# A change to a kernel

A Trainium2 kernel in raw Bass. Each change is traced through the code before it is run; then its result is given, and at the end why.

## The inputs

From the reference program:

~~~python
D_MODEL = 1024
BATCH = 1
SEQ = 256
DEPTH = 2
HEAD_DIM = 64
N_SB_HEADS = 12
SB_WIDTH = N_SB_HEADS * HEAD_DIM
N_MEM_HEADS = 4
MEM_WIDTH = N_MEM_HEADS * HEAD_DIM
MEM_TOKENS = 256
MIX_WIDTH = SB_WIDTH + MEM_WIDTH
POOL_WINDOWS = (2, 4, 8, 16)
N_POOL_GROUPS = len(POOL_WINDOWS)
POOL_WIDTH = SB_WIDTH
POOL_GROUP = POOL_WIDTH // N_POOL_GROUPS
D_FF = -(-8 * D_MODEL // (3 * 256)) * 256
SB_BLOCK = 128
N_A_LAYERS = DEPTH // 2
N_B_LAYERS = DEPTH - N_A_LAYERS
EPS = 1e-6
DEPTH_2 = 1
N_HEADS_A = 8
N_IDX_HEADS = 8
IDX_DIM = 32
TOPK_TOKENS = 256
N_HEADS_B = 8
N_KV_GROUPS_B = 2
HEADS_PER_GROUP = N_HEADS_B // N_KV_GROUPS_B
CMP_BLOCK = 32
CMP_STRIDE = 16
CMP_HIDDEN = 128
SLC_BLOCK = 64
N_SLC_BLOCKS = 16
WINDOW = 512
FORCED_SCORE = 1.0e4
N_BUCKETS = 32
MAX_DISTANCE = 128
D_FF_2 = 4 * D_MODEL
Q_BLOCK_A = 128
Q_BLOCK_B = 64
W_QA = N_HEADS_A * HEAD_DIM
W_KA = HEAD_DIM
W_VA = HEAD_DIM
W_QI = N_IDX_HEADS * IDX_DIM
W_KI = IDX_DIM
W_WI = N_IDX_HEADS
def setup_inputs(seed=0):
    out = dict(first_inputs(seed))
    for name, value in second_inputs(seed + 1).items():
        if name != "x":
            out[name + "_2"] = value
    return out
def setup_inputs(seed=0):
    import zlib
    import numpy as np
    out = dict(_drawn_inputs(seed))
    spreads = {}
    factors = {'mem_norm': 8.0,
     'kv_norm': 2.841,
     'b_norm_mix': 4.897,
     'norm_mix_2': 3.283,
     'cmp_pe_k_2': 8.0,
     'cmp_pe_v_2': 3.078,
     'norm_mlp_2': 3.141,
     'norm_final_2': 2.727}
    for name, (base, spread) in spreads.items():
        noise = np.random.default_rng([zlib.crc32(name.encode()), seed]).standard_normal(out[name].shape)
        drawn = base * np.exp(spread * noise) if base else spread * noise
        out[name] = __import__('jax').numpy.asarray(drawn.astype(out[name].dtype))
    for name, factor in factors.items():
        out[name] = (out[name] * factor).astype(out[name].dtype)
    return out
~~~

## The kernel

This version passes the check below. Parts that the changes do not touch are left out, as marked.

~~~python
from contextlib import ExitStack
import numpy as np
import concourse.bass as bass
from concourse import mybir
S = 256
D = 1024
P = 128
KC = D // P
FF1 = 2816
FF2 = 4096
SB = 768
HD = 64
UNIT = 2048
NRAW = 4
# ... lines 15 to 19 left out
C_QA, C_KA, C_VA, C_QI, C_KI, C_WI, C_QB, C_KVB, C_GB = 0, 512, 576, 640, 896, 928, 936, 1448, 2216
C_KC, C_VC, C_KS, C_VS, C_KW, C_VW = (C_KVB + 128 * n for n in range(6))
# ... lines 22 to 26 left out
U0, G0, EMPTIED_BY, PAIR = {}, {}, [], []
_u = 0
for _n, _c, _g, _e in JOBS:
    U0[_n], G0[_n] = _u, len(EMPTIED_BY)
# ... lines 31 to 40 left out
NORMS = ["a_mix", "mem", "a_ffn", "b_mix", "b_ffn", "final1", "mix2", "mlp2", "final2"]
NORM = {n: i for i, n in enumerate(NORMS)}
SET = {n: i for i, n in enumerate(["a_mix", "mem", "a_ffn", "b_mix", "b_ffn", "mix2", "branches", "mlp2"])}
# ... lines 44 to 46 left out
def build(nc, A):
# ... lines 48 to 50 left out
    with ctx:
        def sem(name):
            return ctx.enter_context(nc.semaphore(name))
# ... lines 54 to 60 left out
        w_lo = place("w_lo", NRAW * UNIT, f32r)
        raw = place("raw", NRAW * UNIT, at=0)
        w_hi = place("w_hi", NRAW * UNIT, f32r)
        x_sb = place("x_sb", 2 * D)
# ... lines 65 to 76 left out
        xn = place("xn", 2 * D)
# ... lines 78 to 88 left out
        gates = place("gates", 2 * 2 * D, at=r2)
        mlp_a = place("mlp_a", 2 * 1024, at=r2)
        mlp_b = place("mlp_b", 2 * 1024, at=work_b)
        gfin = place("gfin", D, at=work_b)
# ... lines 93 to 99 left out
        projA = over("projA", 2 * D)
        memx = over("memx", 2 * D)
# ... lines 102 to 113 left out
        qB = over("qB", 2 * D)
# ... lines 115 to 120 left out
        sb_neg_r = place("sb_neg_r", 384, f32r, at=cur["at"])
        cur["at"] += 384
        memPB = over("memPB", 4 * 512)
        cur["at"] = r1
        strip = over("strip", 16 * 384)
        front = over("front", 2 * W_FRONT)
        TT = over("TT", 16 * S)
        prob = over("prob", 3 * 384)
# ... lines 129 to 134 stand in the diff
                                                                  "pool_loaded", "out_stored"))
        s_tabp, s_tab, s_tabd, s_strip = sem("table_product"), sem("table_copied"), sem("table_stored"), sem("strips_loaded")
        s_gamT, s_gam = sem("gamma_transposed"), sem("gamma_copied")
        s_ssq, s_rst, s_half, s_sig = sem("squares_summed"), sem("rms_inverted"), sem("half_multiplied"), sem("gates_ready")
        s_tp, s_nhi, s_nlo = sem("normed_transposed"), sem("normed_hi"), sem("normed_lo")
        s_dve, s_act = sem("dve_chain"), sem("act_chain")
        s_gfin, s_tin, s_sbc = sem("final_gamma_loaded"), sem("table_inputs_loaded"), sem("sb_consts_loaded")
        s_pool, s_poolc, s_grp = sem("pooled"), sem("pooled_copied"), sem("grouped")
        s_ghi, s_glo = sem("grouped_hi"), sem("grouped_lo")
        s_qk, s_qkc = sem("qk_transposed"), sem("qk_copied")
        s_lg, s_m, s_e, s_p = sem("logits"), sem("row_max"), sem("exps"), sem("probs")
        s_pt, s_ptc, s_pv = sem("probs_transposed"), sem("probsT_copied"), sem("values_mixed")
        s_ohi, s_olo = sem("pair_hi"), sem("pair_lo")
        s_z, s_abs, s_sbe, s_sbl, s_tri, s_wt, s_sbpv = (sem(n) for n in ("sb_scores", "sb_negated", "sb_log1p",
            "sb_softplus", "sb_summed", "sb_weights", "sb_mixed"))
        s_neg, s_qkd, s_ptd = sem("sb_mask_rounded"), sem("qk_copied_dve"), sem("probsT_copied_dve")
        s_sg, s_hb, s_ht, s_hhi, s_hlo = (sem(n) for n in ("gate_act", "hidden", "hidden_transposed",
                                                         "hidden_hi", "hidden_lo"))
        s_x2p, s_x2h, s_x2, s_gel, s_cmpp, s_cmpc = (sem(n) for n in ("cmp_tokens", "cmp_hi", "cmp_lo",
            "cmp_gelu", "cmp_kv", "cmp_kv_copied"))
        s_uarg, s_tanh = sem("gelu_arg"), sem("gelu_tanh")
        s_clg, s_clm, s_cex, s_cp, s_cpt, s_cptc = (sem(n) for n in ("cmp_logits", "cmp_shifted", "cmp_exps",
            "cmp_probs", "cmp_probsT", "cmp_probsT_copied"))
        s_gb, s_ix, s_rl, s_ac = (sem(n) for n in ("head_gates", "index_products", "index_relu",
                                                       "index_summed"))
        s_mx = sem("branches_mixed")
        s_sel = sem("selection_ready")
        s_idr = sem("identity_rounded")
        s_fin = sem("final_rows")
        s_ind = sem("cmp_inputs_loaded")
        s_gm = sem("gated_product")
        s_peT, s_pec, s_x2t = sem("embeddings_transposed"), sem("embeddings_copied"), sem("cmp_tokens_transposed")
        def tok(t, cols, T):
            return t[:, T * cols:(T + 1) * cols]
# ... lines 169 to 176 left out
        def ring(t, u):
            return t[:, (u % NRAW) * UNIT:(u % NRAW + 1) * UNIT]
# ... lines 179 to 202 left out
        def mem_probsT(h, lo=0, hi=512):
            return (pb, pt)[h // 2][:, 512 * (h % 2) + lo:512 * (h % 2) + hi]
        def sb_half(t, p, e, lo=0, hi=384):
            return t[:, 768 * (p % 2) + 384 * e + lo:768 * (p % 2) + 384 * e + hi]
        block = ctx.enter_context(nc.Block())
        PASSES = ((0, 0), (0, 1), (1, 0))
        @block.sync
# ... lines 210 to 217 stand in the diff
                sp.dma_start(ring(raw, us)[:, 0:n], src).then_inc(s_raw[us % NRAW], 16)
            def job(name, lo=0, hi=None):
                for j in range(lo, hi or dict((n, c) for n, c, _, _ in JOBS)[name]):
                    load(U0[name] + j, 0, A[name][j * P:(j + 1) * P, :])
            def job_loop(name, lo, n):
# ... lines 223 to 229 stand in the diff
            sp.dma_start(poolM[:, :], A["pool"]).then_inc(s_pin, 16)
            sp.dma_start(wgrp[0:96, :].rearrange("p (c n) -> p c n", c=8),
                         A["a_w_group"].rearrange("g (c p) n -> p (g c) n", p=96)).then_inc(s_pin, 16)
            sp.dma_start(relb[0:32, :], A["rel_bias_2"]).then_inc(s_tin, 16)
            sp.dma_start(onehot[0:33, :], A["onehot"]).then_inc(s_tin, 16)
            for name in ("mem_a", "mem_b", "a_out"):
                job(name)
            sp.dma_start(sbc[:, :], A["sb_consts"]).then_inc(s_sbc, 16)
            job("a_gu", 0, 2)
            job_loop("a_gu", 2, 5)
            for name in ("a_down", "kv", "q", "b_out"):
                job(name)
            job("b_gu", 0, 2)
            job_loop("b_gu", 2, 5)
            for name in ("b_down", "front"):
                job(name)
            load(U0["front_rest"], 0, A["front_rest"], 8 * 192)
            for name in ("cmp", "gates", "branch_a", "branch_b", "out2"):
                job(name)
            job_loop("up2", 0, 4)
            job_loop("down2", 0, 4)
            for T in range(2):
                sp.wait_ge(s_fin, T + 2)
                sp.dma_start(A["out"][T * P:(T + 1) * P, :], tok(xn, D, T)).then_inc(s_out, 16)
            sp.wait_ge(s_out, 32)
        @block.gpsimd
        def _(pool):
            pool.wait_ge(s_tab, 1)
            pool.dma_start(A["table"], stage[0:16, 0:512]).then_inc(s_tabd, 16)
            pool.wait_ge(s_mm, U0["b_down"] + 1)
            pool.dma_start(gfin[:, :], A["final_norm"].partition_broadcast(P)).then_inc(s_gfin, 16)
            pool.wait_ge(s_mm, U0["b_down"] + 11)
            pool.wait_ge(s_tabd, 16)
            pool.dma_start(strip[:, :].rearrange("p (h c) -> p h c", h=16),
                           bass.AP(A["table"].tensor, 0, [[1, P], [512, 16], [1, 384]])).then_inc(s_strip, 16)
            pool.dma_start(caus[:, :], A["causal"]).then_inc(s_strip, 16)
            for n, kv in enumerate(("k", "v")):
                pool.dma_start(per[16 * n:16 * n + 16, :], A[f"cmp_pe_{kv}_2"].rearrange("(j r) d -> j (r d)", r=2))\
                    .then_inc(s_ind, 16)
                pool.dma_start(w2[:, HD * n:HD * n + HD], A[f"cmp_w2_{kv}_2"]).then_inc(s_ind, 16)
            pool.wait_ge(s_mm, U0["down2"] + 1)
            pool.dma_start(gfin[:, :], A["norm_final_2"].partition_broadcast(P)).then_inc(s_gfin, 16)
        @block.scalar
        def _(act):
            A_ = nc.scalar.activation
# ... lines 275 to 279 left out
            def split_hi(us, i=0, n=UNIT):
                act.wait_ge(s_raw[us % NRAW], 16 * (us // NRAW + 1) + 16 * i)
                if not (isinstance(i, int) and us + 4 * i < NRAW):
                    act.wait_ge(s_mm, 4 * i + us - NRAW + 1)
                A_(ring(w_hi, us)[:, 0:n], ring(raw, us)[:, 0:n], ACT.Copy).then_inc(s_hi, 1)
            def split_job(name, n):
                for j in range(n):
                    split_hi(U0[name] + j)
            def squares(name, src, nb):
                for T in range(2):
                    ins = A_(tok(xn, D, T)[:, 512 * nb:512 * nb + 512], tok(src, D, T)[:, 512 * nb:512 * nb + 512],
                             ACT.Square, accum_out=ssq[:, 2 * nb + T:2 * nb + T + 1])
                if nb:
                    ins.then_inc(s_ssq, 1)
            def transposed_hi(k, dsts, banks):
                for r in banks:
                    act.wait_ge(s_tp, 4 * k + r + 1)
                    for j in range(2):
                        for g, hi in dsts:
                            c = 2 * r + j
                            src = bank(4 + r, S * j, S * j + S)
                            if g is None:
                                ins = A_(ch(hi, c), src, ACT.Copy)
                            else:
                                ins = A_(ch(hi, c), src, ACT.Copy, scale=gam[:, g + c:g + c + 1])
                    ins.then_inc(s_nhi, 1)
            def enter_norm(norm, prev, set_, dsts, following):
                split_hi(U0[following])
                split_hi(U0[following] + 1)
                transposed_hi(SET[set_], dsts, (0, 1))
                act.wait_ge(s_gdve, emptied(G0[prev], "dve"))
                squares(norm, x_sb, 0)
                transposed_hi(SET[set_], dsts, (2, 3))
                act.wait_ge(s_gdve, emptied(G0[prev] + 1, "dve"))
                squares(norm, x_sb, 1)
            def mem_exps(stage, h):
                act.wait_ge(s_m, A0[stage] + h + 1)
                for T in range(2):
                    ins = A_(mem_probs(stage, h, S * T, S * T + S), bank(MEM_L[h // 2] + h % 2, S * T, S * T + S), ACT.Exp,
                             bias=m_max[h][:, T:T + 1], accum_out=m_sum[h][:, T:T + 1])
                ins.then_inc(s_e, 1)
            def mem_copy(stage, p):
                act.wait_ge(s_pt, A0[stage] + 2 * p + 1)
                A_(mem_probsT(2 * p), bank(MEM_T[p]), ACT.Copy).then_inc(s_ptc, 1)
            def mem_hi(stage, p):
                pair_hi((O0[stage] + p, 6 + p), s_pv, A0[stage] + 2 * p + 2)
            def pair_hi(end, sem_, val):
                o, c = end
                act.wait_ge(sem_, val)
                A_(ch(m_hi, c), bank(OB + o % 2, 0, S), ACT.Copy).then_inc(s_ohi, 1)
            act.wait_ge(s_cst, 32)
            A_(ident_r[:, :], ident[:, :], ACT.Copy).then_inc(s_idr, 1)
            act.wait_ge(s_gamT, 1)
            A_(gam[:, 0:NGROW], bank(0, 0, NGROW), ACT.Copy).then_inc(s_gam, 1)
            act.wait_ge(s_gam, 1)
            def presplit(name):
                for j in range(2):
                    split_hi(U0[name] + j)
            def rest(name, n):
                for j in range(2, n):
                    split_hi(U0[name] + j)
            def empty_group(g, view, norm, func=ACT.Copy, hi=512):
                act.wait_ge(s_rst, NORM["mix2" if norm == "front" else norm] + 1)
                for T in range(2):
                    ins = A_(view[:, T], bank(2 * PAIR[g] + T, 0, hi), func, scale=rst[norm][:, T:T + 1])
                ins.then_inc(s_gact, 1)
            def both(t, cols, lo, n=512):
# ... lines 347 to 357 stand in the diff
            split_hi(U0["in"] + 2)
            transposed_hi(k_m, to_m, (1,))
            split_hi(U0["in"] + 3)
            transposed_hi(k_m, to_m, (2,))
            split_hi(U0["mem_a"])
            transposed_hi(k_m, to_m, (3,))
            def empty_wide(name, dst, units, norm, then):
                act.wait_ge(s_mm, U0[name] + units)
                empty_group(G0[name], both(dst, D, 0), norm)
                split_hi(then)
                empty_group(G0[name] + 1, both(dst, D, 512), norm)
            empty_wide("in", projA, 4, "a_mix", U0["mem_a"] + 1)
# ... lines 370 to 376 left out
            for r in range(4):
                act.wait_ge(s_pool, r + 1)
                A_(poolT[0:96, 512 * r:512 * r + 512], ps[0:96, 4 + r, :], ACT.Copy).then_inc(s_poolc, 1)
# ... lines 380 to 382 left out
            for c in range(6):
                act.wait_ge(s_grp, c + 1)
                g = 8 * len(GAMMAS) + c
                A_(ch(m_hi, c), bank(c % 4, 0, S), ACT.Copy, scale=gam[:, g:g + 1]).then_inc(s_ghi, 1)
            def q_copy(k, dst, b, scale):
                act.wait_ge(s_qk, k + 1)
                A_(dst, bank(b), ACT.Copy, scale=scale).then_inc(s_qkc, 1)
            act.wait_ge(s_tabp, 1)
            A_(stage[0:16, 0:512], ps[0:16, 6, 0:512], ACT.Copy).then_inc(s_tab, 1)
# ... lines 392 to 402 left out
            def gated_act(name, done, norm):
                act.wait_ge(s_rst, NORM[norm] + 1)
                def body(bs, i, last=False, final=False):
                    b_of = bs + 2 * i
                    if not last:
                        for q in range(1 if final else 2):
                            split_hi(U0[name] + 2 * bs + 2 + q, i)
# ... lines 410 to 412 left out
                        for T in range(2):
                            g0 = 1024 * (bs % 2) + 256 * T
                            ins = A_(mlp_a[:, g0:g0 + 256], bank(2 * PAIR[G0[name] + bs] + T, 0, 256), ACT.Sigmoid,
                                     scale=rst[norm][:, T:T + 1])
                        ins.then_inc(s_sg, 1)
                        if final:
                            split_hi(U0[name] + 2 * bs + 3)
                    if last or not isinstance(b_of, int) or b_of >= 1:
                        b = bs - 1
                        act.wait_ge(s_ht, done + b + 1 + 2 * i)
                        A_(h_hi[:, bass.ds(512 * b + 1024 * i, 512)], bank(4 + b % 2), ACT.Copy).then_inc(s_hhi, 1)
# ... lines 424 to 434 left out
            for j in range(2, 10):
                split_hi(U0["a_down"] + j)
            split_hi(U0["a_down"] + 10)
            enter_norm("b_mix", "a_down", "b_mix", [(GCOL["kv_norm"], a_hi), (GCOL["b_norm_mix"], m_hi)], "kv")
            for b in range(3):
                split_hi(U0["kv"] + 2 * b + 2)
                if b < 2:
                    split_hi(U0["kv"] + 2 * b + 3)
                act.wait_ge(s_mm, U0["kv"] + 2 * b + 2)
                empty_group(G0["kv"] + b, both(kvB, 2 * SB, 512 * b), "b_mix")
            split_hi(U0["q"] + 1)
# ... lines 446 to 449 left out
            split_hi(U0["b_out"])
            split_hi(U0["b_out"] + 1)
            act.wait_ge(s_half, HALF["q"] + 1)
            empty_group(G0["q"], both(qB, D, 0), "b_mix")
            act.preload_act_table_set("natural_log_exp_and_others")
            act.wait_ge(s_sbc, 16)
            A_(sb_neg_r[:, :], sb_neg, ACT.Copy).then_inc(s_neg, 1)
            q_copy(6, ch(qTB, 0, 2), 4, HD ** -0.5)
            act.wait_ge(s_mm, U0["q"] + 4)
            empty_group(G0["q"] + 1, both(qB, D, 512), "b_mix")
            def sb_softplus(p):
                powered = []
                for e in range(2):
# ... lines 463 to 465 left out
                    A_(v, v, ACT.Exp).then_inc(s_act, 1)
                    powered.append(chain[0])
                for e in range(2):
                    act.wait_ge(s_act, powered[e])
                    v = sb_half(sbE, p, e)
                    A_(v, v, ACT.Ln, bias=1.0).then_inc(s_sbe, 1)
            def sb_weights(p):
# ... lines 473 to 475 left out
                A_(sbW[:, 768 * (p % 2):768 * (p % 2) + 768].rearrange("p (z n) -> p z n", z=2),
# ... lines 477 to 507 left out
            for b in range(5):
                us = U0["front"] + 2 * b + 2
# ... lines 510 to 517 left out
                act.wait_ge(s_mm, min(us, U0["cmp"]))
# ... lines 519 to 521 left out
            A_(gb.rearrange("p (t n) -> p t n", t=2), both(front, W_FRONT, C_GB, 24), ACT.Sigmoid).then_inc(s_gb, 1)
            act.preload_act_table(ACT.Exp)
            act.wait_ge(s_peT, 1)
            A_(peT, bank(6, 0, 32), ACT.Copy).then_inc(s_pec, 1)
            act.wait_ge(s_x2p, 1)
            A_(x2h, pb[:, 0:960], ACT.Copy).then_inc(s_x2h, 1)
# ... lines 528 to 530 left out
            def index_relu(h):
# ... lines 532 to 534 left out
                A_(pt[:, 512 * (h % 2):512 * (h % 2) + 512], bank(L0 + h % 2), ACT.Relu).then_inc(s_rl, 1)
# ... lines 536 to 538 left out
            A_(gth, ga2, ACT.Tanh).then_inc(s_tanh, 1)
# ... lines 540 to 543 left out
            A_(vcmp, bank(7, 0, 128), ACT.Copy).then_inc(s_cmpc, 1)
# ... lines 545 to 550 left out
            A_(pc_v, pc_v, ACT.Exp).then_inc(s_cex, 1)
            split_hi(U0["gates"] + 2)
            act.wait_ge(s_cpt, 1)
            A_(pct[:, :], bank(7), ACT.Copy).then_inc(s_cptc, 1)
# ... lines 555 to 557 left out
            for i in range(n + 5):
# ... lines 559 to 568 left out
                if 2 <= i < n + 2:
# ... lines 570 to 572 left out
                    A_(pt[:, 512 * (a % 2):512 * (a % 2) + 384], bank(TB + a % 2, 0, 384), ACT.Copy).then_inc(s_ptc, 1)
# ... lines 574 to 578 left out
            for n in range(2):
                v = both(gates, 2 * D, D * n, D)
                A_(v, v, ACT.Sigmoid).then_inc(s_sig, 1)
# ... lines 582 to 589 left out
            def up2(bs, i, last=False, final=False):
                b_of = bs + 2 * i
                if not last:
                    for q in range(1 if final else 2):
                        split_hi(U0["up2"] + 2 * bs + 2 + q, i)
# ... lines 595 to 597 left out
                    for T in range(2):
                        r0 = 1024 * (bs % 2) + 512 * T
                        ins = A_(mlp_a[:, r0:r0 + 512], bank(2 * PAIR[G0["up2"] + bs] + T), ACT.Relu,
                                 scale=rst["mlp2"][:, T:T + 1])
                    ins.then_inc(s_gact, 1)
                    if final:
                        split_hi(U0["up2"] + 2 * bs + 3)
                if last or not isinstance(b_of, int) or b_of >= 1:
                    b = bs - 1
                    act.wait_ge(s_ht, 22 + b + 1 + 2 * i)
                    A_(h_hi[:, bass.ds(1024 * b + 2048 * i, 1024)],
                       ps[:, 4 + 2 * (b % 2):6 + 2 * (b % 2), :].rearrange("p z n -> p (z n)"), ACT.Copy)\
# ... lines 610 to 619 left out
            for nb in range(2):
                act.wait_ge(s_gdve, emptied(G0["down2"] + nb, "dve"))
                squares("final2", x_sb, nb)
        @block.vector
        def _(dve):
# ... lines 625 to 630 left out
            def split_lo(us, i=0, n=UNIT):
                dve.wait_ge(s_hi, us + 1 + 4 * i)
                V.tensor_tensor(ring(w_lo, us)[:, 0:n], ring(raw, us)[:, 0:n],
                                ring(w_hi, us)[:, 0:n].bitcast(fp32), ALU.subtract).then_inc(s_lo, 1)
            def presplit(name):
                for j in range(2):
                    split_lo(U0[name] + j)
            def rest(name, n):
                for j in range(2, n):
                    split_lo(U0[name] + j)
            def inverse_rms(name):
# ... lines 642 to 644 left out
                link(V.tensor_scalar(var, var, 1.0 / D, EPS, ALU.mult, ALU.add))
# ... lines 646 to 654 left out
            def transposed_lo(k, dsts, banks):
                for r in banks:
                    dve.wait_ge(s_nhi, 4 * k + r + 1)
                    for j in range(2):
                        for g, hi, lo in dsts:
                            c = 2 * r + j
                            src, h = bank(4 + r, S * j, S * j + S), ch(hi, c).bitcast(fp32)
                            if g is None:
                                ins = V.tensor_tensor(ch(lo, c), src, h, ALU.subtract)
                            else:
                                ins = V.scalar_tensor_tensor(ch(lo, c), src, gam[:, g + c:g + c + 1], h,
                                                             ALU.mult, ALU.subtract)
                    ins.then_inc(s_nlo, 1)
            def half_done(name, nb, units):
                if nb == 0:
# ... lines 670 to 672 left out
            def add_to_x(name, units, nb):
                half_done(name, nb, units)
                v = x_sb[:, :].rearrange("p (t n) -> p t n", t=2)[:, :, 512 * nb:512 * nb + 512]
                V.tensor_tensor(v, v, pair_banks(PAIR[G0[name] + nb]), ALU.add).then_inc(s_gdve, 1)
            def enter_norm(norm, prev, units, set_, dsts, following):
                split_lo(U0[following])
                split_lo(U0[following] + 1)
# ... lines 680 to 684 left out
            def pair_lo(end):
                o, c = end
                dve.wait_ge(s_ohi, o + 1)
                V.tensor_tensor(ch(m_lo, c), bank(OB + o % 2, 0, S), ch(m_hi, c).bitcast(fp32),
                                ALU.subtract).then_inc(s_olo, 1)
# ... lines 690 to 709 left out
            V.memset(relb[32:33, :], NEG).then_inc(s_dve, 1)
            V.memset(cw[:, 60:80], 0.0).then_inc(s_dve, 1)
            chain[0] += 2
            link(V.memset(pc[:, :], 0.0))
            dve.wait_ge(s_gam, 1)
            g1, g2 = GCOL["norm_mix_2"], GCOL["final_norm"]
            V.tensor_tensor(gam[:, g1:g1 + 8], gam[:, g1:g1 + 8], gam[:, g2:g2 + 8], ALU.mult).then_inc(s_dve, 1)
# ... lines 717 to 726 stand in the diff
            transposed_lo(k_m, to_m, (1,))
            split_lo(U0["in"] + 3)
            transposed_lo(k_m, to_m, (2,))
            split_lo(U0["mem_a"])
            transposed_lo(k_m, to_m, (3,))
            split_lo(U0["mem_a"] + 1)
            inverse_rms("mem").then_inc(s_rst, 1)
            presplit("mem_b")
            presplit("a_out")
            for c in range(6):
                dve.wait_ge(s_ghi, c + 1)
                g = 8 * len(GAMMAS) + c
                V.scalar_tensor_tensor(ch(m_lo, c), bank(c % 4, 0, S), gam[:, g:g + 1], ch(m_hi, c).bitcast(fp32),
                                       ALU.mult, ALU.subtract).then_inc(s_glo, 1)
# ... lines 741 to 753 left out
            def gated_dve(name, done, norm):
                def body(bs, i, last=False, final=False):
                    b_of = bs + 2 * i
                    if not last:
                        for q in range(1 if final else 2):
                            split_lo(U0[name] + 2 * bs + 2 + q, i)
# ... lines 760 to 762 left out
                        def times(dst, lo, sem_):
# ... lines 764 to 767 left out
                            ins.then_inc(sem_, 1)
# ... lines 769 to 773 left out
                        if final:
                            split_lo(U0[name] + 2 * bs + 3)
                    if last or not isinstance(b_of, int) or b_of >= 1:
# ... lines 777 to 779 left out
                        V.tensor_tensor(h_lo[:, cols], bank(4 + b % 2), h_hi[:, cols].bitcast(fp32), ALU.subtract)\
# ... lines 781 to 848 left out
            def final_rows(name, dst, load_no, sem_):
                dve.wait_ge(s_gfin, 16 * load_no)
                for T in range(2):
                    ins = V.scalar_tensor_tensor(tok(dst, D, T), tok(x_sb, D, T), rst[name][:, T:T + 1], gfin[:, :],
# ... lines 853 to 880 left out
            V.tensor_tensor(x2l, pb[:, 0:960], x2h.bitcast(fp32), ALU.subtract).then_inc(s_x2, 1)
# ... lines 882 to 926 left out
            V.tensor_tensor(pc_v, pc_v, per_row(cmx), ALU.subtract).then_inc(s_clm, 1)
# ... lines 928 to 935 left out
            split_lo(U0["gates"] + 2)
            split_lo(U0["gates"] + 3)
# ... lines 938 to 941 left out
            for i in range(n + 5):
# ... lines 943 to 985 left out
                if i in GATE_SPLIT:
                    split_lo(U0["gates"] + GATE_SPLIT[i])
            gv = gates[:, :].rearrange("p (t n) -> p t n", t=2)
            split_lo(U0["branch_b"])
            dve.wait_ge(s_mm, U0["branch_a"] + 2)
            dve.wait_ge(s_sig, 1)
            for nb in range(2):
                v = gv[:, :, 512 * nb:512 * nb + 512]
                V.tensor_tensor(v, v, pair_banks(PAIR[G0["branch_a"] + nb]), ALU.mult).then_inc(s_gdve, 1)
            split_lo(U0["branch_b"] + 1)
            split_lo(U0["out2"])
            dve.wait_ge(s_sig, 2)
            for nb in range(2):
                half_done("branch_b", nb, 2)
                va = gv[:, :, 512 * nb:512 * nb + 512]
                vb = gv[:, :, D + 512 * nb:D + 512 * nb + 512]
                V.tensor_tensor(vb, vb, pair_banks(PAIR[G0["branch_b"] + nb]), ALU.mult).then_inc(s_gdve, 1)
                dve.wait_ge(s_gdve, emptied(G0["branch_b"] + nb, "dve"))
                V.tensor_tensor(va, va, vb, ALU.add).then_inc(s_mx, 1)
                if nb:
                    split_lo(U0["out2"] + 1)
                transposed_lo(SET["branches"], [(None, a_hi, a_lo)], (2 * nb, 2 * nb + 1))
            rest("out2", 4)
            enter_norm("mlp2", "out2", 4, "mlp2", [(GCOL["norm_mlp_2"], a_hi, a_lo)], "up2")
            def up2(bs, i, last=False, final=False):
                b_of = bs + 2 * i
                if not last:
                    for q in range(1 if final else 2):
                        split_lo(U0["up2"] + 2 * bs + 2 + q, i)
# ... lines 1015 to 1020 left out
                    if final:
                        split_lo(U0["up2"] + 2 * bs + 3)
                if last or not isinstance(b_of, int) or b_of >= 1:
# ... lines 1024 to 1026 left out
                    V.tensor_tensor(h_lo[:, cols], ps[:, 4 + 2 * (b % 2):6 + 2 * (b % 2), :].rearrange("p z n -> p (z n)"),
                                    h_hi[:, cols].bitcast(fp32), ALU.subtract).then_inc(s_hlo, 1)
# ... lines 1029 to 1042 left out
        def _(pe):
            MM = nc.tensor.matmul
            def group_free(g):
                before = [h for h in range(g) if PAIR[h] == PAIR[g]]
                if before:
                    e = EMPTIED_BY[before[-1]]
                    pe.wait_ge(s_gact if e == "act" else s_gdve, emptied(before[-1], e))
            def mult_pieces(us, pieces, parts, first, last, before=None, need=None):
                wp = [ring(t, us) for t in (w_hi, w_lo)]
                for n, (c, b, wd, off) in enumerate(pieces):
                    if before and n in before:
                        before[n]()
                    if need:
                        need(c)
                    for pn, (ap_, wp_) in enumerate(PASSES):
                        for T in range(2):
                            ins = MM(ps[:, b + T, 0:wd], chT(parts[ap_], c, T), wp[wp_][:, off:off + wd],
                                     start=(c == first and pn == 0), stop=(c == last and pn == 2))
                return ins
            def block_unit(us, i, q, g, parts, wd=512, nk=4, before=None, need=None):
# ... lines 1063 to 1069 stand in the diff
                    return mult_pieces(U0[name] + j, [(c0 + 2 * j + k, 2 * PAIR[g + nb], 512, D * k + 512 * nb)
                                                      for k in ks], parts, *lim, need=need)
                group_free(g)
                first_j = 0
                if between:
                    pe.wait_ge(s_lo, U0[name] + 1)
                    columns(0, 0)
                    between()
                    group_free(g + 1)
                    columns(0, 1).then_inc(s_mm, 1)
                    first_j = 1
                def right_free(also):
                    def call():
                        group_free(g + 1)
# ... lines 1084 to 1096 stand in the diff
                        columns(j, 0).then_inc(s_half, 1)
                        columns(j, 1, (0,))
                        if tail:
                            tail()
                        columns(j, 1, (1,)).then_inc(s_mm, 1)
                    else:
                        mult_pieces(us, pieces, parts, *lim, before=calls, need=need)\
                            .then_inc(s_mm, 1)
                if last_j < n:
                    pe.wait_ge(s_lo, U0[name] + n - 1)
                    columns(n - 2, 0)
                    columns(n - 2, 1, (0,))
                    pe.wait_ge(s_lo, U0[name] + n)
# ... lines 1110 to 1112 left out
                    if tail:
                        tail()
                    columns(n - 1, 1, (1,)).then_inc(s_mm, 1)
            def block_job(name, n, parts, before=None, need=None):
                for b in range(n):
                    group_free(G0[name] + b)
                    for q in range(2):
                        block_unit(U0[name] + 2 * b + q, 0, q, G0[name] + b, parts,
                                   before=before if b + q == 0 else None, need=need if b == 0 else None)
            def normed(set_):
                seen = set()
                def need(c):
                    if c // 2 not in seen:
                        seen.add(c // 2)
                        pe.wait_ge(s_nlo, 4 * SET[set_] + c // 2 + 1)
                return need
            def flips(src, banks):
                for r in banks:
                    for j in range(2):
                        c = 2 * r + j
                        for T in range(2):
                            ins = nc.tensor.transpose(bank(4 + r, S * j + P * T, S * j + P * T + P),
                                                      src(T)[:, P * c:P * c + P], ident[:, :])
                    ins.then_inc(s_tp, 1)
            def x_flips(prev, nb):
                def call():
                    pe.wait_ge(s_gdve, emptied(G0[prev] + nb, "dve"))
                    flips(lambda T: tok(x_sb, D, T), (2 * nb, 2 * nb + 1))
                return call
# ... lines 1142 to 1149 stand in the diff
                    pe.wait_ge(s_mem, 16)
# ... lines 1151 to 1157 stand in the diff
            for r in range(4):
                for c in (2 * r, 2 * r + 1):
                    o = S * (c % 2)
                    for T in range(2):
                        m0 = 1024 * T + S * (c // 2)
                        ins = MM(ps[0:96, 4 + r, o + P * T:o + S], tok(projA, D, T)[:, 96 * c:96 * c + 96],
                                 poolM[:, m0 + P * T:m0 + S], start=(T == 0), stop=(T == 1))
                ins.then_inc(s_pool, 1)
# ... lines 1166 to 1193 left out
            two_chunks(4, lambda c, T: tok(projA, D, T)[:, SB + P * c:SB + P * c + P])
            two_chunks(5, mem_keys(0))
            def mem_logits(stage, p, qT, mkT):
                for T in range(2):
                    for e in range(2):
                        r = slice(64 * e, 64 * e + 64)
# ... lines 1200 to 1239 left out
            wide_job("a_out", 4, MH, tail=x_flips("a_out", 0))
            def gated_pe(name, done, set_, prev):
                need = normed(set_)
                def mult(bs, i):
# ... lines 1244 to 1249 left out
                    for q in range(2):
                        block_unit(U0[name] + 2 * bs + q, i, q, G0[name] + bs, AH,
                                   before={2: x_flips(prev, 1)} if start and q == 0 else None,
                                   need=need if start else None)
# ... lines 1254 to 1279 left out
            wide_job("a_down", 11, HH, need=hidden(0), between=a_last_flip, tail=x_flips("a_down", 0))
            block_job("kv", 3, AH, before={2: x_flips("a_down", 1)}, need=normed("b_mix"))
            srcs = {"q": lambda c, T: tok(qB, D, T)[:, P * c:P * c + P],
                    "k": lambda c, T: tok(kvB, 2 * SB, T)[:, P * c:P * c + P], "m": mem_keys(1)}
            def b_round(r, after):
                def call():
                    pe.wait_ge(s_gact, after)
                    t, c0 = B_ROUNDS[r]
                    two_chunks(4 + (r if r < 4 else r % 2), lambda c, T: srcs[t](c0 + c, T))
# ... lines 1289 to 1381 left out
            for r in range(8):
# ... lines 1383 to 1389 left out
                if r < 5:
                    c0 = (C_QA, C_QA + 256, C_QB, C_QB + 256, C_QI)[r]
# ... lines 1392 to 1395 left out
                else:
                    c0 = (C_KS, C_KW)[r - 6]
                    flip64(b, 0, c0)
                    flip64(b, S, c0 + HD).then_inc(s_qk, 1)
            pe.wait_ge(s_x2, 1)
            pe.wait_ge(s_qkc, 15)
            for n in range(2):
                us = U0["cmp"] + n
                pe.wait_ge(s_lo, us + 1)
# ... lines 1405 to 1411 left out
            def index_products(h):
# ... lines 1413 to 1415 left out
                for T in range(2):
                    c0 = S * (8 + h // 4) + P * T
                    ins = MM(bank(L0 + h % 2, S * T, S * T + S), TT[r, c0:c0 + P], TT[r, 11 * S:12 * S],
# ... lines 1419 to 1436 left out
            for T in range(2):
                for h in range(8):
                    c0 = 60 * T + 15 * (h // 2)
                    r = slice(64 * (h % 2), 64 * (h % 2) + 64)
                    ins = MM(bank(4 + h % 2, c0, c0 + 15), q_head(4, h, T), kcmpT[r, 15 * (h // 4):15 * (h // 4) + 15],
                             start=True, stop=True)
            ins.then_inc(s_clg, 1)
            block_job("gates", 1, AH)
# ... lines 1445 to 1451 left out
            def gate_piece(n):
                u, k = 2 + n // 4, n % 4
                us, g = U0["gates"] + u, G0["gates"] + u // 2
                if n % 8 == 0:
                    group_free(g)
                if k == 0:
                    pe.wait_ge(s_lo, us + 1)
                ins = mult_pieces(us, [(4 * (u % 2) + k, 2 * PAIR[g], 512, 512 * k)], AH, 0, KC - 1)
# ... lines 1460 to 1463 left out
            for i in range(n + 3):
# ... lines 1465 to 1489 left out
                if i >= 3:
# ... lines 1491 to 1501 left out
                    v = [tok(front, W_FRONT, T)[:, u["v"]:u["v"] + HD] for T in range(2)]
# ... lines 1503 to 1505 left out
            wide_job("branch_a", 2, MH)
            def mix_flips(nb):
                def call():
                    pe.wait_ge(s_mx, nb + 1)
                    flips(lambda T: tok(gates, 2 * D, T), (2 * nb, 2 * nb + 1))
                return call
            wide_job("branch_b", 2, MH, c0=4, tail=mix_flips(0))
            wide_job("out2", 4, AH, before={0: {2: mix_flips(1)}}, need=normed("branches"), tail=x_flips("out2", 0))
            up_need = normed("mlp2")
            def up_mult(bs, i):
# ... lines 1516 to 1521 left out
                for q in range(2):
                    block_unit(U0["up2"] + 2 * bs + q, i, q, G0["up2"] + bs, AH,
                               before={2: x_flips("out2", 1)} if start and q == 0 else None,
                               need=up_need if start else None)
# ... lines 1526 to 1535 left out
                ins.then_inc(s_ht, 1)
            up_mult(0, 0)
            up_mult(1, 0)
            up_flip(0, 0)
            with pe.Fori(0, 3) as i:
                up_mult(2, i)
                up_flip(1, i)
                up_mult(3, i)
# ... lines 1544 to 1549 stand in the diff
def units_of(o0, chunk0, heads):
    out = []
    for h, branches in enumerate(heads):
        for n, b in enumerate(branches):
            end = h % 2 == 1 and n == len(branches) - 1
            out.append({"bias": None, "sel": False, "gate": None, "cmp": False, "head": h, "first": n == 0,
                        "last": n == len(branches) - 1, "pair": (o0 + h // 2, h % 2 == 0 and n == 0),
                        "end": (o0 + h // 2, chunk0 + h // 2) if end else None, **b})
# ... lines 1558 to 1594 left out
def kernel(**inputs):
# ... lines 1596 to 1598 left out
    arrays, A = {}, {}
    def give(name, a):
        a = np.ascontiguousarray(a)
        arrays[f"in_{name}"] = a
        A[name] = nc.dram_tensor(f"in_{name}", a.shape, mybir.dt.from_np(a.dtype), kind="ExternalInput").ap()
    raw = {n: np.asarray(a) for n, a in inputs.items()}
    def wide(w):
        return w.reshape(-1, 2, P, D).transpose(0, 2, 1, 3).reshape(-1, UNIT)
    def blocks(w):
        return w.reshape(2, 4, P, -1, 512).transpose(3, 0, 2, 1, 4).reshape(-1, UNIT)
    def gated(w):
        return w.reshape(2, 4, P, 2, -1, 256).transpose(4, 0, 2, 1, 3, 5).reshape(-1, UNIT)
    w_in_2 = raw["w_in_2"][0]
    for name, w in (("mem_a", blocks(raw["a_w_mem_kv"][0])), ("mem_b", blocks(raw["b_w_mem_kv"][0])),
                    ("in", wide(raw["a_w_in"][0])), ("a_out", wide(raw["a_w_out"][0])),
                    ("a_gu", gated(raw["a_w_gu"][0])), ("a_down", wide(raw["a_w_down"][0])),
                    ("kv", blocks(raw["w_kv"])), ("q", wide(raw["b_w_q"][0])), ("b_out", wide(raw["b_w_out"][0])),
                    ("b_gu", gated(raw["b_w_gu"][0])), ("b_down", wide(raw["b_w_down"][0])),
                    ("front", blocks(w_in_2[:, 0:2048])),
                    ("front_rest", w_in_2[:, 2048:W_FRONT].reshape(KC, P, 192).transpose(1, 0, 2).reshape(P, -1)),
                    ("cmp", np.concatenate([raw[f"cmp_w1_{k}_2"][0].reshape(16, P, P).transpose(1, 0, 2)
                                            .reshape(P, UNIT) for k in "kv"], axis=0)),
                    ("gates", blocks(w_in_2[:, W_FRONT:])), ("branch_a", wide(raw["w_branch_a_2"][0])),
                    ("branch_b", wide(raw["w_branch_b_2"][0])), ("out2", wide(raw["w_out_2"][0])),
                    ("up2", blocks(raw["w_mlp_in_2"][0])), ("down2", wide(raw["w_mlp_out_2"][0]))):
        give(name, w)
    for n in ("x", "mem", "a_w_group", "cmp_pe_k_2", "cmp_w2_k_2", "cmp_pe_v_2", "cmp_w2_v_2"):
        give(n, raw[n][0])
    for n in ("final_norm", "norm_final_2", "rel_bias_2"):
        give(n, raw[n])
    give("gamma_rows", np.concatenate([raw[n].reshape(-1, P) for n in GAMMAS + ["a_scale"]], axis=0))
    for n, a in _constants().items():
        give(n, a)
    A["table"] = nc.dram_tensor("distance_table", (16, 512), mybir.dt.float32).ap()
    A["out"] = nc.dram_tensor("out_0", (S, D), mybir.dt.float32, kind="ExternalOutput").ap()
    build(nc, A)
    r = _run(nc, [arrays], core_ids=[0])
    return r.results[0]["out_0"].reshape(1, S, D)
~~~

## The check

Each version is built for the chip and then run in the instruction-level simulator with its race detector on. The run must end, and the outputs must be finite and agree with the reference within bounds. A version can fail by a data race, a semaphore race, a deadlock, NaN or inf, wrong values, a read of memory that it has not written, or a refusal by the build. The simulator fills memory that was never written with NaN and refuses most reads of bytes that still belong to an earlier tile.

## Change 1, to the kernel above

~~~diff
--- before.py
+++ after.py
@@ -129,6 +129,7 @@
         ps = ctx.enter_context(nc.psum_tensor("ps", [P, 8, 512], fp32))
         L0, TB, OB = 4, 6, 2
         s_raw = [sem(f"raw_loaded{i}") for i in range(NRAW)]
+        s_inl, s_inh, s_ino = sem("first_half_loaded"), sem("first_parts_hi"), sem("first_parts_lo")
         s_hi, s_lo, s_mm = sem("hi_split"), sem("lo_split"), sem("unit_multiplied")
         s_gact, s_gdve = sem("groups_emptied_act"), sem("groups_emptied_dve")
         s_x, s_mem, s_cst, s_pin, s_out = (sem(n) for n in ("x_loaded", "mem_loaded", "consts_loaded",
@@ -210,8 +211,17 @@
         def _(sp):
             sp.dma_start(ident[:, :], A["ident"]).then_inc(s_cst, 16)
             sp.dma_start(gamrow[0:NGROW, :], A["gamma_rows"]).then_inc(s_cst, 16)
-            sp.dma_start(x_sb[:, :].rearrange("p (t d) -> p t d", t=2),
-                         A["x"].rearrange("(t p) d -> p t d", p=P)).then_inc(s_x, 16)
+            def x_half(nb):
+                sp.dma_start(x_sb[:, :].rearrange("p (t d) -> p t d", t=2)[:, :, 512 * nb:512 * nb + 512],
+                             A["x"].rearrange("(t p) d -> p t d", p=P)[:, :, 512 * nb:512 * nb + 512]).then_inc(s_x, 16)
+            def in_half(nb, sem_):
+                sp.dma_start(raw[:, 0:UNIT].rearrange("p (k n) -> p k n", k=2)[:, :, 512 * nb:512 * nb + 512],
+                             A["in"][0:P, :].rearrange("p (k n) -> p k n", k=2)[:, :, 512 * nb:512 * nb + 512])\
+                    .then_inc(sem_, 16)
+            x_half(0)
+            in_half(0, s_inl)
+            x_half(1)
+            in_half(1, s_raw[0])
             def load(us, i, src, n=UNIT):
                 if not (isinstance(i, int) and us + 4 * i < NRAW):
                     sp.wait_ge(s_mm, 4 * i + us - NRAW + 1)
@@ -223,7 +233,7 @@
                 with sp.Fori(0, n) as i:
                     for j in range(lo, lo + 4):
                         load(U0[name] + j, i, A[name][bass.ds(P * j + 4 * P * i, P), :])
-            job("in", 0, 2)
+            job("in", 1, 2)
             sp.dma_start(memx[:, :].rearrange("p (t d) -> p t d", t=2),
                          A["mem"].rearrange("(t p) d -> p t d", p=P)).then_inc(s_mem, 16)
             job("in", 2, 4)
@@ -347,11 +357,20 @@
                 return t[:, 0:2 * cols].rearrange("p (t n) -> p t n", t=2)[:, :, lo:lo + n]
             k_x, k_m = SET["a_mix"], SET["mem"]
             to_a, to_m = [(GCOL["a_norm_mix"], a_hi)], [(GCOL["mem_norm"], m_hi)]
-            transposed_hi(k_x, to_a, range(3))
-            split_hi(U0["in"])
-            transposed_hi(k_x, to_a, (3,))
+            def part_hi(n):
+                if n % 2 == 0:
+                    act.wait_ge(*((s_raw[0], 16) if n else (s_inl, 16)))
+                v = slice(FIRST_PARTS[n], FIRST_PARTS[n] + 512)
+                A_(w_hi[:, v], raw[:, v], ACT.Copy).then_inc(s_hi if n == 3 else s_inh, 1)
+            transposed_hi(k_x, to_a, (0,))
+            part_hi(0)
+            part_hi(1)
+            transposed_hi(k_x, to_a, (1,))
+            part_hi(2)
+            part_hi(3)
             split_hi(U0["in"] + 1)
-            act.wait_ge(s_x, 16)
+            transposed_hi(k_x, to_a, (2, 3))
+            act.wait_ge(s_x, 32)
             squares("a_mix", x_sb, 0)
             squares("a_mix", x_sb, 1)
             transposed_hi(k_m, to_m, (0,))
@@ -717,10 +736,19 @@
             chain[0] += 1
             k_x, k_m = SET["a_mix"], SET["mem"]
             to_a, to_m = [(GCOL["a_norm_mix"], a_hi, a_lo)], [(GCOL["mem_norm"], m_hi, m_lo)]
-            transposed_lo(k_x, to_a, range(3))
-            split_lo(U0["in"])
-            transposed_lo(k_x, to_a, (3,))
+            def part_lo(n):
+                dve.wait_ge(*((s_hi, 1) if n == 3 else (s_inh, n + 1)))
+                v = slice(FIRST_PARTS[n], FIRST_PARTS[n] + 512)
+                V.tensor_tensor(w_lo[:, v], raw[:, v], w_hi[:, v].bitcast(fp32), ALU.subtract)\
+                    .then_inc(s_lo if n == 3 else s_ino, 1)
+            transposed_lo(k_x, to_a, (0,))
+            part_lo(0)
+            part_lo(1)
+            transposed_lo(k_x, to_a, (1,))
+            part_lo(2)
+            part_lo(3)
             split_lo(U0["in"] + 1)
+            transposed_lo(k_x, to_a, (2, 3))
             inverse_rms("a_mix").then_inc(s_rst, 1)
             transposed_lo(k_m, to_m, (0,))
             split_lo(U0["in"] + 2)
@@ -1063,7 +1091,8 @@
                 pe.wait_ge(s_lo, us + 1 + 4 * i)
                 mult_pieces(us, [(nk * q + k, 2 * PAIR[g], wd, wd * k) for k in range(nk)], parts, 0, KC - 1,
                             before, need).then_inc(s_mm, 1)
-            def wide_job(name, n, parts, c0=0, before=None, need=None, tail=None, between=None):
+            def wide_job(name, n, parts, c0=0, before=None, need=None, tail=None, between=None,
+                         in_parts=False):
                 g = G0[name]
                 lim = (c0, c0 + 2 * n - 1)
                 def columns(j, nb, ks=(0, 1)):
@@ -1084,13 +1113,22 @@
                         if also:
                             also()
                     return call
+                def part_ready(n, also):
+                    def call():
+                        pe.wait_ge(*((s_lo, 1) if n == 3 else (s_ino, n + 1)))
+                        if also:
+                            also()
+                    return call
                 last_j = n - 2 if name in HALF and n > 2 else n
                 for j in range(first_j, last_j):
                     us = U0[name] + j
-                    pe.wait_ge(s_lo, us + 1)
+                    if not (j == 0 and in_parts):
+                        pe.wait_ge(s_lo, us + 1)
                     pieces = [(c0 + 2 * j + k, 2 * PAIR[g + nb], 512, D * k + 512 * nb)
                               for nb in range(2) for k in range(2)]
                     calls = dict(before.get(j, {})) if before else {}
+                    if j == 0 and in_parts:
+                        calls = {n: part_ready(n, calls.get(n)) for n in range(4)}
                     if j == 0:
                         calls[2] = right_free(calls.get(2))
                     if j == n - 1 and name in HALF:
@@ -1142,8 +1180,9 @@
             MH, AH, HH = (m_hi, m_lo), (a_hi, a_lo), (h_hi, h_lo)
             pe.wait_ge(s_cst, 32)
             nc.tensor.transpose(bank(0, 0, NGROW), gamrow[0:NGROW, :], ident[0:NGROW, 0:NGROW]).then_inc(s_gamT, 1)
-            pe.wait_ge(s_x, 16)
-            flips(lambda T: tok(x_sb, D, T), range(4))
+            for nb in range(2):
+                pe.wait_ge(s_x, 16 * nb + 16)
+                flips(lambda T: tok(x_sb, D, T), (2 * nb, 2 * nb + 1))
             pe.wait_ge(s_gam, 1)
             def mem_flip(r):
                 def call():
@@ -1151,7 +1190,8 @@
                     pe.wait_ge(s_nlo, 4 * SET["a_mix"] + r + 1)
                     flips(lambda T: tok(memx, D, T), (r,))
                 return call
-            wide_job("in", 4, AH, before={r: {3: mem_flip(r)} for r in range(4)}, need=normed("a_mix"))
+            wide_job("in", 4, AH, before={r: {3: mem_flip(r)} for r in range(4)}, need=normed("a_mix"),
+                     in_parts=True)
             block_job("mem_a", 1, MH, need=normed("mem"))
             pe.wait_ge(s_pin, 32)
             pe.wait_ge(s_gact, emptied(G0["in"] + 1, "act"))
@@ -1544,6 +1584,7 @@
                 up_flip(2, i)
             wide_job("down2", 16, HH, need=lambda c: pe.wait_ge(s_hlo, 22 + c // 4 + 1),
                      between=lambda: up_flip(7, 0))
+FIRST_PARTS = (0, 1024, 512, 1536)
 B_ROUNDS = [("k", 0), ("k", 2), ("k", 4), ("m", 0), ("q", 0), ("q", 2), ("q", 4), ("q", 6)]
 SB_BANK, MEM_L, MEM_T = (6, 0, 4), (6, 0), (4, 6)
 CAUSAL = ((0, 128), (128, 384))
~~~

### Trace

1. The diff in order.
 - New semaphores `s_inl`, `s_inh`, `s_ino`.
 - SP: the one `x` DMA becomes `x_half(0)` and `x_half(1)`, both adding 16 to `s_x`. Unit 0 of `in` becomes two DMAs into `raw` slot 0, on `s_inl` and `s_raw[0]`.
 - SP: `job("in", 1, 2)` skips unit 0.
 - ACT: `part_hi(0..3)` replaces `split_hi(U0["in"])`; the bank 6 and 7 copies move later; `s_x` is waited at 32.
 - DVE: `part_lo(0..3)` replaces the first `split_lo`, with the matching reorder.
 - PE: `wide_job` gains `in_parts` and `part_ready`; the flips of `x_sb` go in two halves with waits at 16 and 32; the call for `in` passes `in_parts=True`.
 - Module: `FIRST_PARTS = (0, 1024, 512, 1536)`.

2. Do the DMA halves match the parts? `in_half(0)` writes `raw` columns 0:512 and 1024:1536; `in_half(1)` writes 512:1024 and 1536:2048. Parts 0 and 1 read 0:512 and 1024:1536 after `s_inl` 16. Parts 2 and 3 read 512:1024 and 1536:2048 after `s_raw[0]` 16. Both sides view as [128, 2, 512], and DMA writes to SBUF are allowed. Each load wait here has a semaphore with only one DMA behind it at that count. The pieces match.

3. Do later counts on `s_raw[0]` hold? `in_half(1)` brings it to 16. Unit 4 is loaded after `s_mm` 1 and brings it to 32, which `split_hi` expects as `16 * (4 // 4 + 1)`. The count is unchanged.

4. Do the hi and lo counts hold? ACT adds `s_inh` 1, 2, 3 for parts 0, 1, 2, then `s_hi` 1 for part 3. DVE waits `s_inh` 1, 2, 3, then `s_hi` 1, and posts `s_ino` 1, 2, 3, then `s_lo` 1. `split_hi(U0["in"] + 1)` posts `s_hi` 2, and `split_lo` waits for 2. Each semaphore is incremented by one in-order engine. Operands are SBUF, with the same 32-bit types as in the old split.

5. Does PE read each part after it is ready? At j = 0 the pieces have offsets `D * k + 512 * nb`: 0, 1024, 512, 1536 for n = 0..3. `part_ready` waits `s_ino` 1, 2, 3, and for n = 3 `s_lo` 1. The offsets equal `FIRST_PARTS`. The hi part is covered because each lo part waited for it. `calls[2]` becomes `right_free(part_ready(2, None))`, and the `part_ready(3, ...)` call keeps `mem_flip(0)`. The comprehension reads the old `calls` before rebinding, and its `n` does not change the job's `n`.

6. Can slot 0 be overwritten too soon? Unit 4's load waits `s_mm` 1, posted by the last multiplication of unit 0. PE had by then waited for all three `s_ino` counts and `s_lo` 1, so DVE had finished reading `raw` and ACT had finished its parts. The reuse of `w_hi` and `w_lo` hangs on the same `s_mm` 1.

7. Can the reorder deadlock? PE posts `s_gamT`, then needs only `s_x` for the four flips, giving `s_tp` 1 to 4. It then waits `s_gam`, which ACT posts before `transposed_hi`. ACT runs bank 4, parts 0 and 1, bank 5, parts 2 and 3, unit 1, banks 6 and 7. DVE follows in the same order.
 PE at j = 0 needs `s_nlo` 1 and the parts; j = 1 needs `s_nlo` 2 and `s_lo` 2; j = 2 needs `s_nlo` 3 and `s_lo` 3. DVE posts `s_lo` 3 after `transposed_lo(k_m, ..., (0,))`, whose source `mem_flip(0)` was issued at j = 0. `mem_flip(1)` at j = 1 waits `s_nlo` 2. No cycle appears.

8. Do banks 4 to 7 collide? PE finishes the flip of bank 4 + r before ACT passes `s_tp` r + 1. DVE reads the bank after `s_nhi` r + 1, and `mem_flip(r)` overwrites it after `s_nlo` r + 1. The late banks 6 and 7 are guarded by `s_nlo` 3 and 4. Different engines hold any given bank in turn.

9. Is `s_x` sound? The increments are now from two DMAs:
 `x_half(0)` gives `.then_inc(s_x, 16)`,
 `in_half(0, s_inl)`,
 `x_half(1)` gives `.then_inc(s_x, 16)`.
 SP places no wait between them, so both x transfers can be in flight at once. PE waits `pe.wait_ge(s_x, 16 * nb + 16)`: 16 for nb = 0, then 32 for nb = 1.
 The DMA page of the Trainium skill says that a completion is sixteen separate increments of 1 from the participating engines, that completion is not FIFO per issuing engine, and that two DMAs in flight on one semaphore let a wait at 16 pass before the first has landed. Here k is 16 for 128 partitions. Fifteen increments from `x_half(0)` and one from `x_half(1)` make 16 while a share of the first half is missing.

10. Does anything else protect the first flips? Before them PE waits `s_cst` 32, which covers `ident` and `gamrow` only. Nothing tells PE that `x_half(0)` is complete. The transposes for banks 4 and 5 read `x_sb` columns 0:512 of both tokens, exactly the bytes in question. The wait at 16 can thus be met by different increments, and the read of the first half is unordered with its write. The final count 32 is sound: both DMAs must be complete, so the second flips and ACT's `squares` after `act.wait_ge(s_x, 32)` are covered.

11. Do the other early shared semaphores show the same pattern? `s_cst` is waited at 32 for its two DMAs and `s_pin` at 32; neither wait is at a partial sum. `s_raw` is one semaphore per slot and `s_gfin`'s second DMA is issued much later, after `s_mm`. Step 9 is the one printed partial wait with two DMAs in flight. Some waits on `s_tin` and `s_ind` are in left-out lines and stay unjudged.

12. Weighing. The split, the counts, the slots and the order of PE, ACT and DVE close. The remaining fault is the wait on `s_x` at 16, met by either of two outstanding DMAs. A detector should see it at the first flip, as a semaphore race; the data race on `x_sb` follows from the same wait. Values would probably be right if the simulated DMAs finish in order, so a detector that trusts one queue's order would let the version pass. The forecast is a semaphore race at `pe.wait_ge(s_x, 16)`.

Verdict before the run: it fails with a semaphore race (chance of passing: 22 in 100).

### Result

The version failed with a semaphore race.

~~~text
SemaphoreRace: PE (I-3134) waits for semaphore $112 x_loaded >= 16, which can be met by SP (I-109) (incremented it to 16) and also by SP (I-111) (incremented it to 32): on hardware the wait may pass after either.
~~~

## Trying a fix

Steps 9 and 10 found it: the message's `x_loaded` is `s_x`, PE waits for 16, and the two SP increments to 16 and 32 are `x_half(0)` and `x_half(1)`. Each half needs its own semaphore. Step 11 clears the other printed partial waits.

~~~diff
--- before.py
+++ after.py
@@ -131,4 +131,5 @@
         s_raw = [sem(f"raw_loaded{i}") for i in range(NRAW)]
         s_inl, s_inh, s_ino = sem("first_half_loaded"), sem("first_parts_hi"), sem("first_parts_lo")
+        s_xf = sem("x_first_half_loaded")
         s_hi, s_lo, s_mm = sem("hi_split"), sem("lo_split"), sem("unit_multiplied")
         s_gact, s_gdve = sem("groups_emptied_act"), sem("groups_emptied_dve")
@@ -212,14 +213,14 @@
             sp.dma_start(ident[:, :], A["ident"]).then_inc(s_cst, 16)
             sp.dma_start(gamrow[0:NGROW, :], A["gamma_rows"]).then_inc(s_cst, 16)
-            def x_half(nb):
+            def x_half(nb, sem_):
                 sp.dma_start(x_sb[:, :].rearrange("p (t d) -> p t d", t=2)[:, :, 512 * nb:512 * nb + 512],
-                             A["x"].rearrange("(t p) d -> p t d", p=P)[:, :, 512 * nb:512 * nb + 512]).then_inc(s_x, 16)
+                             A["x"].rearrange("(t p) d -> p t d", p=P)[:, :, 512 * nb:512 * nb + 512]).then_inc(sem_, 16)
             def in_half(nb, sem_):
                 sp.dma_start(raw[:, 0:UNIT].rearrange("p (k n) -> p k n", k=2)[:, :, 512 * nb:512 * nb + 512],
                              A["in"][0:P, :].rearrange("p (k n) -> p k n", k=2)[:, :, 512 * nb:512 * nb + 512])\
                     .then_inc(sem_, 16)
-            x_half(0)
+            x_half(0, s_xf)
             in_half(0, s_inl)
-            x_half(1)
+            x_half(1, s_x)
             in_half(1, s_raw[0])
             def load(us, i, src, n=UNIT):
@@ -371,5 +372,6 @@
             split_hi(U0["in"] + 1)
             transposed_hi(k_x, to_a, (2, 3))
-            act.wait_ge(s_x, 32)
+            act.wait_ge(s_xf, 16)
+            act.wait_ge(s_x, 16)
             squares("a_mix", x_sb, 0)
             squares("a_mix", x_sb, 1)
@@ -1182,5 +1184,5 @@
             nc.tensor.transpose(bank(0, 0, NGROW), gamrow[0:NGROW, :], ident[0:NGROW, 0:NGROW]).then_inc(s_gamT, 1)
             for nb in range(2):
-                pe.wait_ge(s_x, 16 * nb + 16)
+                pe.wait_ge((s_xf, s_x)[nb], 16)
                 flips(lambda T: tok(x_sb, D, T), (2 * nb, 2 * nb + 1))
             pe.wait_ge(s_gam, 1)
~~~

Each x semaphore now has one DMA and reaches exactly 16, so PE's first flips can only follow `x_half(0)` and the second flips `x_half(1)`; ACT waits for both before `squares`. The load order and the early start are kept. One more semaphore should fit. The remaining risks are a left-out wait on `s_x`, a detector that treats the interleaved column halves as overlapping, and a fault that the first stop hid. Chance of passing: 88 in 100.

The patched version passed the check.

The run confirms that the patched version passes the check; it was not run on a chip. The patch cures the fault and gives up no overlap: both x DMAs still go out with no wait between them. ACT's two waits add no order, since `transposed_hi` has already waited for `s_tp` up to 4, which PE posts after both halves. The forecast's left-out wait on `s_x` was a guess, and no failure came of it. No other printed place needs mending.

## Why change 1 failed

The rule that decides the case comes from the message and from the Trainium skill's DMA page: a DMA's 16 is a sum of up to sixteen separate completions, so with two DMAs in flight on one semaphore a wait for less than their sum can pass before the first has landed. By that page a chip could transpose stale columns of `x_sb`. Before the change a single DMA fed `s_x`, so its wait at 16 had one possible source.

On a chip. Chip behaviour of this version: not run.

The trace in hindsight. The forecast before the run was right. Step 9 decided it, with two outstanding increments against the wait at 16, and step 10 correctly found that `s_cst` 32 gives no cover. Its remark that the count 32 is sound also holds, because 32 needs both DMAs.

The patched version keeps the parts, the slot 0 reuse and the reordered banks, so the conclusions of steps 2 to 8 are borne out in the simulator. The doubt in step 12, that a detector might trust one queue's order, is settled for this wait: here it does not. Whether the values would have been right was not shown. Step 11 left `s_tin` and `s_ind` unjudged because some of their waits are in left-out lines; the passing run reported nothing there.

To carry over. When several DMAs add to one semaphore, as after a load is split, check every wait below the full sum. It is safe where each increment that it does not count is ordered after the wait, or after the increments that it counts. Otherwise wait for the full sum, order the DMAs, or give the DMA that the partial wait is for its own semaphore.
